# A change to a kernel

A Trainium2 kernel in Tile for eight cores. Each change is traced through the code before it is run; then its result is given, and at the end why.

## The inputs

From the reference program:

~~~python
D_MODEL = 1024
BATCH = 1
SEQ = 1024
DEPTH = 1
CHUNK = 64
LEFT_CHUNKS = 8
BAND = LEFT_CHUNKS + 1
N_MEM = 256
D_MIX = D_MODEL
ATT_HEADS = 8
ATT_HEAD_DIM = 64
D_ATT = ATT_HEADS * ATT_HEAD_DIM
CONV_GROUPS = 8
CONV_GROUP_DIM = 64
D_CONV = CONV_GROUPS * CONV_GROUP_DIM
CONV_W = 3
MAX_REL = 256
N_REL = 2 * MAX_REL + 1
D_IN_PROJ = 3 * D_ATT + 3 * D_CONV
X_HEADS = 4
X_HEAD_DIM = 128
D_X = X_HEADS * X_HEAD_DIM
N_EXPERTS = 32
TOP_K = 4
D_FF = D_MODEL
SWIGLU_LIMIT = 7.0
SWIGLU_ALPHA = 1.702
EXPERT_BLOCK = 128
EPS = 1e-6
NEG_INF = -1e30
kernel_name = "hybrid_chunk_attn_shortconv_memxattn_moe"
_drawn_inputs = setup_float32
def setup_float32(seed: int = 0) -> dict:
    key = jax.random.key(0)
    ks = jax.random.split(key, 26)
    f32 = jnp.float32
    def nrm(k, shape, scale):
        return jax.random.normal(k, shape, f32) * scale
    def gain(k, shape):
        return 1.0 + 0.1 * jax.random.normal(k, shape, f32)
    L = DEPTH
    return {
        "x": nrm(ks[0], (BATCH, SEQ, D_MODEL), 1.0),
        "mem": nrm(ks[1], (BATCH, N_MEM, D_MODEL), 1.0),
        "norm_mix_g": gain(ks[2], (L, D_MODEL)),
        "w_in": nrm(ks[3], (L, D_MODEL, D_IN_PROJ), D_MODEL ** -0.5),
        "q_norm_g": gain(ks[4], (L, ATT_HEAD_DIM)),
        "k_norm_g": gain(ks[5], (L, ATT_HEAD_DIM)),
        "rel_bias": nrm(ks[6], (L, ATT_HEADS, N_REL), 0.5),
        "conv_w": nrm(ks[7], (L, CONV_W, D_CONV), 0.5),
        "out_norm_a_g": gain(ks[8], (L, D_ATT)),
        "out_norm_b_g": gain(ks[9], (L, D_CONV)),
        "w_out": nrm(ks[10], (L, D_MIX, D_MODEL), D_MIX ** -0.5),
        "norm_xattn_g": gain(ks[11], (L, D_MODEL)),
        "norm_mem_g": gain(ks[12], (L, D_MODEL)),
        "w_xq": nrm(ks[13], (L, D_MODEL, D_X), D_MODEL ** -0.5),
        "w_xkv": nrm(ks[14], (L, D_MODEL, 2 * D_X), D_MODEL ** -0.5),
        "xq_norm_g": gain(ks[15], (L, X_HEAD_DIM)),
        "xk_norm_g": gain(ks[16], (L, X_HEAD_DIM)),
        "w_xo": nrm(ks[17], (L, D_X, D_MODEL), D_X ** -0.5),
        "norm_ffn_g": gain(ks[18], (L, D_MODEL)),
        "w_router": nrm(ks[19], (L, D_MODEL, N_EXPERTS), D_MODEL ** -0.5),
        "b_router": nrm(ks[20], (L, N_EXPERTS), 0.01),
        "w_gate_up": nrm(ks[21], (L, N_EXPERTS, D_MODEL, 2 * D_FF), D_MODEL ** -0.5),
        "b_gate_up": nrm(ks[22], (L, N_EXPERTS, 2 * D_FF), 0.02),
        "w_down": nrm(ks[23], (L, N_EXPERTS, D_FF, D_MODEL), D_FF ** -0.5),
        "b_down": nrm(ks[24], (L, N_EXPERTS, D_MODEL), 0.02),
    }
def setup_float32(seed=0):
    import zlib
    import numpy as np
    out = dict(_drawn_inputs(seed))
    spreads = {}
    factors = {'b_gate_up': 6.836, 'b_down': 7.877}
    for name, (base, spread) in spreads.items():
        noise = np.random.default_rng([zlib.crc32(name.encode()), seed]).standard_normal(out[name].shape)
        drawn = base * np.exp(spread * noise) if base else spread * noise
        out[name] = __import__('jax').numpy.asarray(drawn.astype(out[name].dtype))
    for name, factor in factors.items():
        out[name] = (out[name] * factor).astype(out[name].dtype)
    return out
def setup_inputs():
    return {k: jnp.asarray(v).astype(jnp.bfloat16) for k, v in setup_float32(0).items()}
~~~

## The kernel

This version passes the check below. Parts that the changes do not touch are left out, as marked.

~~~python
import concourse.bass as bass
from concourse import mybir
from concourse.libnrt import PhysicalAddress, logical_to_physical_core_id
from concourse.replica_groups import get_dma_mask_from_physical
BF = mybir.dt.bfloat16
F32 = mybir.dt.float32
H = mybir.dt.float16
I32 = mybir.dt.int32
U32 = mybir.dt.uint32
ALL = ("core_a", "core_b", "hbm")
A = mybir.AluOpType
AF = mybir.ActivationFunctionType
AX = mybir.AxisListType
GROUPS = [list(range(8))]
EPS = 1e-6
C = 256
NE = 4
def input_shard_spec():
    return {
        "x": (None, ALL, None),
        "rel_bias": (None, ALL, None),
        "conv_w": (None, None, ALL),
        "w_xkv": (None, None, ALL),
        "w_gate_up": (None, ALL, None, None),
        "b_gate_up": (None, ALL, None),
        "w_down": (None, ALL, None, None),
        "b_down": (None, ALL, None),
    }
def kernel(tc, ins, outs):
    nc = tc.nc
    V, S, PE, G = nc.vector, nc.scalar, nc.tensor, nc.gpsimd
# ... lines 32 to 37 left out
    dr = stack.enter_context(tc.tile_pool(name="dr", bufs=1, space=bass.MemoryType.DRAM))
    p1 = ExitStack()
    a = p1.enter_context(tc.sbuf_pool(name="a", bufs=1))
    b2 = p1.enter_context(tc.sbuf_pool(name="b2", bufs=2))
    ps = p1.enter_context(tc.psum_pool(name="ps", bufs=2))
    R2 = 10
    S.add_instruction(mybir.InstLoadActFuncSet(act_func_set_id=6, name=nc.get_next_instruction_name(), engine=mybir.EngineType.Activation))
    x_own = a.tile([128, 1024], BF, name="x_own")
    nc.sync.dma_start(out=x_own[:], in_=ins["x"][0])
    pid = nc.sync.partition_id()
    w_in_b = a.tile([128, 8, 384], BF, name="w_in_b", tag="w8")
# ... lines 49 to 52 left out
    gm_b = a.tile([128, 2, 8], BF, name="gm_b")
    for i, nm in enumerate(("norm_mix_g", "norm_mem_g")):
        nc.sync.dma_start(out=gm_b[:, i, :], in_=ins[nm][0].rearrange("(p k) -> p k", p=128))
    ones_f = top.tile([128, 128], F32, name="ones_f")
    V.memset(ones_f[:], 1.0)
    ident = top.tile([128, 128], BF, name="ident")
    ident_h = top.tile([128, 128], H, name="ident_h")
    G.affine_select(out=ident_h[:], in_=ones_f[:], pattern=[[-1, 128]], compare_op=A.is_equal, fill=0.0, base=0, channel_multiplier=1)
    G.tensor_copy(ident[:], ident_h[:])
    epst = top.tile([128, 1], F32, name="epst")
    V.memset(epst[:], EPS)
    def rstd(pool, src, scale, name, shape, eps=None, dt=F32, bufs=2):
        t = pool.tile(shape, F32, name=name + "_ln", tag="rs_ln" + str(shape), bufs=1)
        r = pool.tile(shape, dt, name=name + "_rs", tag="rs_rs" + str(shape) + str(dt), bufs=bufs)
        S.activation(t[:], src, AF.Ln, bias=(epst if eps is None else eps)[0:shape[0], :], scale=scale)
        S.activation(r[:], t[:], AF.Exp, scale=-0.5)
        return r
    def transpose_to(dst, src_t, evac, tag="tp"):
        tp = ps.tile([128, 8, 128], H, name="tp", tag="tp")
        for k in range(8):
            PE.transpose(tp[:, k, :], src_t[:, k::8], ident_h[:])
        evac(dst, tp)
    junk = a.tile([128, 1024], H, name="junk")
    hT2 = [a.tile([128, 8, 4, 128], H, name=f"hT{i}", tag=f"hTh{i}") for i in range(2)]
    hTo = b2.tile([128, 8, 128], H, name="hTo", tag="r2", bufs=R2)
    ss = a.tile([128, 2], F32, name="ss")
    S.activation(junk[:, 0:512], x_own[:, 0:512], AF.Square, accum_out=ss[:, 0:1])
    V.scalar_tensor_tensor(junk[:, 512:1024], x_own[:, 512:1024], 1.0, x_own[:, 512:1024], A.mult, A.mult, accum_out=ss[:, 1:2])
    ssum = a.tile([128, 1], F32, name="ssum")
    V.tensor_tensor(ssum[:], ss[:, 0:1], ss[:, 1:2], A.add)
    rx = rstd(b2, ssum[:], 1.0 / 1024, "rx", [128, 1])
    xn = b2.tile([128, 1024], H, name="xn", tag="r2", bufs=R2)
    V.tensor_scalar(xn[:], x_own[:], rx[:], None, A.mult)
    for i in range(2):
        tp = ps.tile([128, 8, 128], H, name="tp", tag="tp")
        for k in range(4):
            PE.transpose(tp[:, k, :], xn[:, 4 * i + k::8], ident_h[:])
        (V.tensor_copy if i == 0 else S.copy)(hTo[:, 4 * i:4 * i + 4, :], tp[:, 0:4, :])
    with tc.collective(replica_groups=GROUPS, shared_outs=[hT2[0][:], hT2[1][:]], sems=2) as cc:
        for i in range(2):
# ... lines 93 to 97 left out
    NOSYNC = mybir.DependencyInfo(mybir.DependencyClass.NoSync, mybir.DependencyReason.SCHED_ONLY)
    def later(i):
        tc.add_manual_dep(i.ins, trig.name, NOSYNC, reason="issue order")
    warm = ps.tile([128, 512], F32, name="warm", tag="mm")
    for _ in range(16):
        PE.matmul(warm[:], lhsT=ident_h[:], rhs=xn[:, 0:512], start=True, stop=True)
    anti = top.tile([128, 128], BF, name="anti")
    G.affine_select(out=anti[:], in_=ones_f[:], pattern=[[1, 128]], compare_op=A.is_equal, fill=0.0, base=-127, channel_multiplier=1)
    ustrict = top.tile([128, 128], BF, name="ustrict")
    G.affine_select(out=ustrict[:], in_=ones_f[:], pattern=[[1, 128]], compare_op=A.is_gt, fill=0.0, base=0, channel_multiplier=-1)
    ones_bf = top.tile([128, 128], BF, name="ones_bf")
    V.memset(ones_bf[:], 1.0)
    ones128 = top.tile([128, 128], BF, name="ones128")
    V.memset(ones128[:], 1.0 / 128)
    blk64 = top.tile([128, 128], BF, name="blk64")
# ... lines 113 to 115 left out
    blk512 = top.tile([128, 128], BF, name="blk512")
# ... lines 117 to 119 left out
    epsy = top.tile([128, 1], F32, name="epsy")
    V.memset(epsy[0:64, :], EPS)
    V.memset(epsy[64:128, :], EPS / 4096)
    iota_c = top.tile([128, C], F32, name="iota_c")
    G.iota(iota_c[:], [[1, C]], base=0, channel_multiplier=0, allow_small_or_imprecise_dtypes=True)
    iota_b = top.tile([128, C], BF, name="iota_b")
    G.tensor_copy(iota_b[:], iota_c[:])
    trash = top.tile([128, 2], F32, name="trash")
    G.iota(trash[:], [[128, 2]], base=1024, channel_multiplier=1, allow_small_or_imprecise_dtypes=True)
    info = top.tile([128, 8, NE, 5], BF, name="info")
# ... lines 130 to 132 left out
    scan01 = top.tile([128, NE, 8], F32, name="scan01")
    V.memset(scan01[:], 1.0)
    V.memset(scan01[:, :, 0:1], 0.0)
    def scale_rows(eng, dst, w, g, n):
        for k in range(n):
            eng.tensor_scalar(dst[:, k, :], w[:, k, :], g[:, k:k + 1], None, A.mult)
    ext = nc.dram_tensor("ext_bias", [768], BF)
# ... lines 140 to 143 left out
    for i in range(2):
        t = b2.tile([128, 1024], BF, name=f"mem{i}", tag="r2", bufs=R2)
# ... lines 146 to 148 left out
    w_xkv_b = b2.tile([128, 8, 128], BF, name="w_xkv_b", tag="r2", bufs=R2)
    later(G.memset(w_xkv_b[0:1, 0, 0:1], 0.0))
    nc.sync.dma_start(out=w_xkv_b[:], in_=ins["w_xkv"][0].rearrange("(p k) c -> p k c", p=128))
    par_b = a.tile([128, 24], BF, name="par_b")
    later(G.memset(par_b[:], 0.0))
# ... lines 154 to 161 left out
    bias = a.tile([128, 5, 128], BF, name="bias")
    later(G.memset(bias[0:1, :, 0:1], 0.0))
    nc.sync.dma_start(out=bias[:], in_=bass.AP(ext, 0, [[1, 128], [128, 5], [1, 128]]))
    par = a.tile([128, 24], F32, name="par")
    g_x, g_o, gqk, gxf, cw = par[:, 0:8], par[:, 8:16], par[:, 16:17], par[:, 17:19], par[:, 19:22]
    bguf = top.tile([128, NE, 16], F32, name="bguf")
    def after(dst, src):
        G.tensor_copy(dst, src)
    w_xq_b = a.tile([128, 8, 512], BF, name="w_xq_b", tag="w8")
    wo = ins["w_out"][0].rearrange("(h r p) n -> h p r n", h=2, p=64)
    w_xo = a.tile([128, 4, 1024], BF, name="w_xo", tag="w8b")
    x3 = top.tile([128, 1024], F32, name="x3")
    h3 = top.tile([128, 1024], H, name="h3")
    bdn = top.tile([128, NE, 8], BF, name="bdn")
    NQ = 4
    CW = 1024 // NQ
    zbufs = [dr.tile([1280, CW], BF, name=f"zbuf{i}") for i in range(NQ)]
    hbuf = dr.tile([1024, 1024], H, name="hbuf")
    zero = a.tile([128, 512], BF, name="zero")
    later(G.memset(zero[:], 0.0))
    wgu_t, wdn_t = [None] * NE, [None] * NE
    def after_act(dst, src):
        S.copy(dst, src)
    def load_gu(e, pool, tag, gate=None, after=after, dyn=None, n=8):
        wg = wgu_t[e] if n < 0 else pool.tile([128, 8, 2048], BF, name=f"wgu{e}", tag=tag)
        ks = range(n) if n > 0 else range(8 + n, 8)
        if gate is not None:
            for k in ks:
                after(wg[0:1, k, 0:1], gate)
        if dyn is None:
            src = ins["w_gate_up"][0, e].rearrange("(p k) n -> p k n", p=128)
        else:
            src = ins["w_gate_up"][0, bass.ds(dyn, 1)].rearrange("o (p k) n -> p (o k) n", p=128)
        for k in ks:
            nc.sync.dma_start(out=wg[:, k, :], in_=src[:, k, :])
        wgu_t[e] = wg
        return wg
    def load_dn(e, pool, tag, gate=None, after=after, dyn=None, n=4):
        wd = wdn_t[e] if n < 0 else pool.tile([128, 8, 1024], BF, name=f"wdn{e}", tag=tag)
        ks = range(0, 2 * n, 2) if n > 0 else range(8 + 2 * n, 8, 2)
        if gate is not None:
            for k in ks:
                after(wd[0:1, k, 0:1], gate)
        if dyn is None:
            src = ins["w_down"][0, e].rearrange("(p k) n -> p k n", p=128)
        else:
            src = ins["w_down"][0, bass.ds(dyn, 1)].rearrange("o (p k) n -> p (o k) n", p=128)
        for k in ks:
            nc.sync.dma_start(out=wd[:, k:k + 2, :], in_=src[:, k:k + 2, :])
        wdn_t[e] = wd
        return wd
    gz = a.tile([128, 1], F32, name="gz")
    V.tensor_scalar(gz[:], hTo[:, 7, 0:1], 0.0, None, A.mult)
    gm = a.tile([128, 2, 8], F32, name="gm")
    V.tensor_scalar(gm[:].rearrange("p i k -> p (i k)"), gm_b[:].rearrange("p i k -> p (i k)"), gz[:], None, A.add)
    g_mix, g_mem = gm[:, 0, :], gm[:, 1, :]
    w_in = a.tile([128, 8, 384], H, name="w_in", tag="w6")
    w_xkv = a.tile([128, 8, 128], H, name="w_xkv")
    scale_rows(V, w_in, w_in_b, g_mix, 8)
    mss = a.tile([128, 2], F32, name="mss")
# ... lines 222 to 226 left out
    g_ffn = a.tile([128, 1024], BF, name="g_ffn")
    later(G.memset(g_ffn[0:1, 0:1], 0.0))
    g_xb = a.tile([128, 1024], BF, name="g_xb")
    later(G.memset(g_xb[0:1, 0:1], 0.0))
    nc.sync.dma_start(out=g_xb[:], in_=bass.AP(ins["norm_xattn_g"], 0, [[0, 128], [1, 1024]]))
    nc.sync.dma_start(out=g_ffn[:], in_=bass.AP(ins["norm_ffn_g"], 0, [[0, 128], [1, 1024]]))
    w_r = a.tile([128, 8, 32], BF, name="w_r")
    later(G.memset(w_r[0:1, 0, 0:1], 0.0))
    nc.sync.dma_start(out=w_r[:], in_=ins["w_router"][0].rearrange("(p k) c -> p k c", p=128))
    b_r = a.tile([128, 32], BF, name="b_r")
    later(G.memset(b_r[0:1, 0:1], 0.0))
    nc.sync.dma_start(out=b_r[:], in_=bass.AP(ins["b_router"], 0, [[0, 128], [1, 32]]))
    G.dma_start(out=bguf[:], in_=ins["b_gate_up"][0].rearrange("e (p c) -> p e c", p=128))
    gk = a.tile([128, 1], F32, name="gk")
    V.tensor_scalar(gk[:], hT2[1][:, 0, 0, 0:1], 0.0, None, A.mult)
    qn = b2.tile([128, 1024], H, name="qn", tag="r2", bufs=R2)
    kn = b2.tile([128, 1024], H, name="kn", tag="r2", bufs=R2)
    vcg = b2.tile([128, 1024], H, name="vcg", tag="r2", bufs=R2)
    bgs = b2.tile([128, 1024], H, name="bgs", tag="r2", bufs=R2)
    u = a.tile([128, 1026], H, name="u")
    cdiag = a.tile([128, 3, 128], H, name="cdiag")
    vtok = b2.tile([128, 8, 128], H, name="vtok", tag="r2", bufs=R2)
    yT = a.tile([128, 1024], H, name="yT")
    AB = [ps.tile([128, 2, 512], F32, name="AB", tag="big") for _ in range(2)]
    Cc = [ps.tile([128, 512], F32, name="Cc", tag="mm") for _ in range(2)]
    def proj(kh, hf, ms=(2, 0, 1)):
        for m in ms:
            dst = {0: AB[hf][:, 0, :], 1: AB[hf][:, 1, :], 2: Cc[hf][:]}[m]
            for k in range(4):
                PE.matmul(dst, lhsT=w_in[:, 4 * kh + k, m * 128:(m + 1) * 128], rhs=hT2[kh][:, 4 * hf:4 * hf + 4, k, :], start=kh == 0 and k == 0, stop=kh == 1 and k == 3, skip_group_check=True)
    HF = [slice(hf * 512, hf * 512 + 512) for hf in range(2)]
    hi = slice(64, 128)
    msqs, rs, hms, sps, pts, pTs, yps = {}, {}, [], {}, {}, {}, {}
    def square(hf):
        sq = b2.tile([128, 512], BF, name="sq", tag="sq")
        S.activation(sq[:], AB[hf][:, 0, :], AF.Square)
        msqs[hf] = sq
    def meansq_r(hf):
        rs[hf] = rstd(b2, rs[hf][:], 1.0, "rqk", [128, 512], bufs=1)
    def meansq(hf, r=True):
        msq = ps.tile([128, 512], F32, name="msq", tag="tp")
        PE.matmul(msq[:], lhsT=blk64[:], rhs=msqs[hf][:], start=True, stop=True)
        rs[hf] = msq
        if r:
            meansq_r(hf)
    def evac_b(hf):
        S.copy(bgs[hi, HF[hf]], Cc[hf][0:64, :])
    def evac_v(hf):
        V.tensor_copy(vcg[:, HF[hf]], AB[hf][:, 1, :])
    def evac_u(hf):
        V.scalar_tensor_tensor(u[hi, 2 + hf * 512:514 + hf * 512], Cc[hf][hi, :], 1.0 / 64, vcg[hi, HF[hf]], A.mult, A.mult)
    def evac_qk(hf):
        V.scalar_tensor_tensor(qn[0:64, HF[hf]], AB[hf][0:64, 0, :], gqk[0:64, :], rs[hf][0:64, :], A.mult, A.mult)
        V.scalar_tensor_tensor(kn[0:64, HF[hf]], AB[hf][hi, 0, :], gqk[hi, :], rs[hf][hi, :], A.mult, A.mult)
    def vtr(hf):
        tp = ps.tile([128, 8, 128], H, name="tpv", tag="tp")
        for i in range(4):
            tb = 4 * hf + i
            PE.transpose(tp[:, i, :], vcg[:, tb * 128:(tb + 1) * 128], ident_h[:])
        V.tensor_copy(vtok[:, 4 * hf:4 * hf + 4, 0:64], tp[:, 0:4, 0:64])
    def mem_sq(i):
        S.activation(junk[:], ms_t[i][:], AF.Square, bias=gz[:], accum_out=mss[:, i:i + 1])
    def mem_norm():
        mrs = rstd(b2, mss[:], 1.0 / 1024, "rm", [128, 2])
        for i in range(2):
            hm = b2.tile([128, 1024], H, name="hm", tag="r2", bufs=R2)
            V.tensor_scalar(hm[:], ms_t[i][:], mrs[:, i:i + 1], None, A.mult)
            hms.append(hm)
    def nkj(b):
        nk = min(b, 4) + 1
        return nk, 5 - nk
    def scores(b):
        nk, j0 = nkj(b)
        if b == 1:
            sp = (sps["t"], 512)
        else:
            t = ps.tile([128, 512], F32, name="sp2", tag="tp") if b == 2 else ps.tile([128, 1024], F32, name="sp", tag="big")
            sps["t"] = t
            sp = (t, 0)
        t, o = sp
        sps[b] = sp
        q_b = qn[:, b * 128:(b + 1) * 128]
        at = lambda j, n=1: t[:, o + (j - j0) * 128:o + (j - j0 + n) * 128]
        for j in range(j0, 5):
            first = (j - j0) % 4 == 0
            PE.matmul(at(j), lhsT=bias[:, 4 - j, :], rhs=anti[:], start=first, stop=False, skip_group_check=True)
        kb = (b - nk + 1) * 128
        n1 = min(nk, 4)
        PE.matmul(at(j0, n1), lhsT=q_b, rhs=kn[:, kb:kb + n1 * 128], start=False, stop=True, skip_group_check=True)
        if nk == 5:
            PE.matmul(at(4), lhsT=q_b, rhs=kn[:, b * 128:(b + 1) * 128], start=False, stop=True, skip_group_check=True)
    def soft(b):
        nk, j0 = nkj(b)
        t, o = sps[b]
        src = t[:, o:o + nk * 128]
        negm = b2.tile([128, 1], F32, name="negm", tag="negm", bufs=3)
        V.tensor_reduce(negm[:], src, AX.X, A.max, negate=True)
        pt = b2.tile([128, 640], H, name="pt", tag="pt", bufs=3)
        S.activation(pt[:, 0:nk * 128], src, AF.Exp, bias=negm[:])
        pts[b] = pt
    def ptr(b):
        nk, j0 = nkj(b)
        tp = ps.tile([128, 1024], H, name="tpp", tag="tp")
        for j in range(nk):
            PE.transpose(tp[:, j * 128:(j + 1) * 128], pts[b][:, j * 128:(j + 1) * 128], ident_h[:])
        pT = b2.tile([128, 640], H, name="pT", tag="pT")
        V.tensor_copy(pT[:, 0:nk * 128], tp[:, 0:nk * 128])
        pTs[b] = pT
    def pv(b):
        nk, j0 = nkj(b)
        yp = ps.tile([128, 128], F32, name="yp", tag="mm")
        for j in range(nk):
            PE.matmul(yp[:], lhsT=vtok[:, b - nk + 1 + j, :], rhs=pTs[b][:, j * 128:(j + 1) * 128], start=j == 0, stop=j == nk - 1)
        yps[b] = yp
    def fin_l(b):
        ld = b2.tile([64, 128], F32, name="ld", tag="ld")
        S.activation(ld[:], yps[b][hi, :], AF.Ln)
        S.activation(ld[:], ld[:], AF.Exp, scale=-1.0)
        sps[b] = ld
    def fin(b):
        V.tensor_tensor(yT[0:64, b * 128:(b + 1) * 128], yps[b][0:64, :], sps[b][:], A.mult)
    def conv(hf):
        cvp = ps.tile([128, 512], F32, name="cvp", tag="tp")
        for w in range(3):
            PE.matmul(cvp[:], lhsT=cdiag[:, w, :], rhs=u[:, hf * 512 + w:hf * 512 + w + 512], start=w == 0, stop=w == 2)
        V.tensor_tensor(yT[hi, HF[hf]], cvp[hi, :], bgs[hi, HF[hf]], A.mult)
    hmT = [b2.tile([128, 8, 128], H, name=f"hmT{i}", tag="r2", bufs=R2) for i in range(2)]
    kvm = a.tile([128, 256], H, name="kvm")
    def mem_tr(i, hf):
        tp = ps.tile([128, 8, 128], H, name="tph", tag="tp")
        for k in range(4):
            PE.transpose(tp[:, k, :], hms[i][:, 4 * hf + k::8], ident_h[:])
        S.copy(hmT[i][:, 4 * hf:4 * hf + 4, :], tp[:, 0:4, :])
    def mem_kv(i):
        kvp = ps.tile([128, 128], F32, name="kvp", tag="mm")
        for k in range(8):
            PE.matmul(kvp[:], lhsT=w_xkv[:, k, :], rhs=hmT[i][:, k, :], start=k == 0, stop=k == 7)
        S.copy(kvm[:, i * 128:(i + 1) * 128], kvp[:])
    att = ExitStack()
    att.enter_context(tc.manual_schedule(engines={PE.engine, V.engine, S.engine}))
    V.memset(qn[64:128, :], 0.0)
    V.memset(kn[64:128, :], 0.0)
    V.memset(u[0:64, :], 0.0)
    V.memset(u[64:128, 0:2], 0.0)
    V.memset(vtok[:, :, 64:128], 1.0)
    proj(0, 0)
    proj(1, 0)
    mem_sq(0)
    evac_b(0)
    square(0)
    proj(0, 1, (2,))
    meansq(0)
    evac_v(0)
    V.tensor_scalar(par[:], par_b[:], gk[:], None, A.add)
    V.tensor_scalar(gqk[0:64, :], gqk[0:64, :], 0.125, None, A.mult)
    evac_u(0)
    mem_sq(1)
    proj(0, 1, (0, 1))
    evac_qk(0)
    V.memset(bias[0:64, 0, 0:64], -1e30)
    V.memset(bias[64:128, 4, 64:128], -1e30)
    proj(1, 1)
    mem_norm()
    evac_b(1)
    square(1)
    vtr(0)
    scores(0)
    scores(1)
    meansq(1, False)
    soft(0)
    meansq_r(1)
    evac_v(1)
    soft(1)
    ptr(0)
    evac_u(1)
    ptr(1)
    evac_qk(1)
    pv(0)
    scores(2)
    pv(1)
    fin_l(0)
    soft(2)
    fin(0)
    scores(3)
    vtr(1)
    for w in range(3):
        G.tensor_scalar(cdiag[:, w, :], ident_h[:], cw[:, w:w + 1], None, A.mult)
    G.tensor_tensor(w_xkv[:], w_xkv_b[:], g_mem.unsqueeze(2).to_broadcast([128, 8, 128]), A.mult)
    w_out = []
    for n in range(2):
        t = a.tile([128, 8, 512], BF, name=f"w_out{n}", tag=f"hTh{n}")
        after(t[0:1, 0, 0:1], w_xq_b[0:1, 0, 0:1])
        after(t[64:65, 0, 0:1], w_xq_b[64:65, 0, 0:1])
        for q in range(2):
            nc.sync.dma_start(out=t[64 * q:64 * q + 64, :, :], in_=wo[q][:, :, n * 512:(n + 1) * 512])
        w_out.append(t)
    for b in range(3, 8):
        fin_l(b - 2)
        soft(b)
        ptr(b - 1)
        fin(b - 2)
        if b < 7:
            scores(b + 1)
        pv(b - 1)
        if b == 4 or b == 5:
            conv(b - 4)
        if b < 7:
            mem_tr((b - 3) // 2, (b - 3) % 2)
        if b == 5:
            mem_kv(0)
        if b == 7:
            mem_kv(1)
        if b == 7:
            kva = a.tile([128, 8, 256], H, name="kva")
            with tc.collective(replica_groups=GROUPS, shared_outs=[kva[:]], sems=1) as cc:
                inc = cc.remote_dma_broadcast_einops(kva[:], kvm[:], remote_sem=cc.sems[0], repeat="R p f -> S p R f")
                cc.wait_inc(cc.sems[0], inc, acquire=[kva[:]])
            load_gu(0, wpool, "wguA", w_out[1][0:1, 0, 0:1])
    ptr(7)
    fin_l(6)
    fin(6)
    pv(7)
    fin_l(7)
    fin(7)
    att.close()
    gx = a.tile([128, 1], F32, name="gx")
    V.tensor_scalar(gx[:], gxf[:, 0:1], gxf[:, 1:2], 128.0 ** -0.5, A.mult, A.mult)
    knx = a.tile([128, 4, 256], H, name="knx")
    vx = a.tile([128, 8, 128], H, name="vx")
    def memory_keys():
        ksq = b2.tile([128, 4, 256], BF, name="ksq", tag="r2", bufs=R2)
        S.activation(ksq[:], kva[:, 0:4, :], AF.Square)
        for i in range(2):
            kms = ps.tile([128, 512], F32, name="kms", tag="mm")
            PE.matmul(kms[:], lhsT=ones128[:], rhs=ksq[:, 2 * i:2 * i + 2, :], start=True, stop=True)
            r = rstd(b2, kms[:], 1.0, "rk", [128, 512], bufs=1)
            V.tensor_tensor(knx[:, 2 * i:2 * i + 2, :].rearrange("p h m -> p (h m)"), kva[:, 2 * i:2 * i + 2, :].rearrange("p h m -> p (h m)"), r[:], A.mult)
        tp = ps.tile([128, 8, 128], H, name="tpx", tag="tp")
        for hh in range(4):
            for i in range(2):
                PE.transpose(tp[:, hh * 2 + i, :], kva[:, 4 + hh, i * 128:(i + 1) * 128], ident_h[:])
        V.tensor_copy(vx[:], tp[:])
        return ksq[:, 2:4, :]
    Y = a.tile([128, 8, 128], H, name="Y")
    with tc.collective(replica_groups=GROUPS, shared_outs=[Y[:]], sems=1) as cc:
        inc = cc.remote_dma_broadcast_einops(Y[:], yT[:].rearrange("p (s t) -> p s t", s=8), remote_sem=cc.sems[0], rearrange="R p S t -> S p R t")
        cc.wait_inc(cc.sems[0], inc, acquire=[Y[:]])
    warm = ps.tile([128, 2, 512], F32, name="warm2", tag="big")
    def keep_warm(rhs, n):
        for _ in range(n):
            PE.matmul(warm[:, 0, :], lhsT=(ident if rhs.dtype == BF else ident_h)[:], rhs=rhs, start=True, stop=True)
    keep_warm(memory_keys(), 9)
    ysq = b2.tile([128, 8, 128], BF, name="ysq", tag="r2", bufs=R2)
    V.tensor_tensor(ysq[:, 0:4, :], Y[:, 0:4, :], Y[:, 0:4, :], A.mult)
    S.activation(ysq[:, 4:8, :], Y[:, 4:8, :], AF.Square)
    gateY = Y[0:1, 0, 0:1]
    load_gu(1, wpool, "wguB", gateY)
# ... lines 484 to 488 left out
    for i in range(NQ):
        nc.sync.dma_start(out=zbufs[i][:].rearrange("(k p) n -> p k n", p=128), in_=zero[:, 0:CW].unsqueeze(1).to_broadcast([128, 10, CW]))
    yms = ps.tile([128, 128], F32, name="yms", tag="mm")
    for rr in range(8):
        PE.matmul(yms[:], lhsT=blk512[:], rhs=ysq[:, rr, :], start=rr == 0, stop=rr == 7)
    ry = rstd(b2, yms[:], 1.0, "ry", [128, 128], epsy, dt=F32)
    Yn = b2.tile([128, 8, 128], H, name="Yn", tag="r2", bufs=R2)
    mix = ps.tile([128, 2, 512], F32, name="mix", tag="big")
# ... lines 497 to 503 left out
    x2 = b2.tile([128, 1024], F32, name="x2", tag="r4", bufs=1)
    xg32 = b2.tile([128, 1024], F32, name="xg32", tag="xg32", bufs=1)
    def norm_rows(res, nm, gain, dst, copy):
        s1 = b2.tile([128, 2], F32, name=nm + "s2", tag="nrs2")
        for n in range(2):
            h = slice(n * 512, (n + 1) * 512)
            S.activation(junk[:, h], res[:, n, :], AF.Square, accum_out=s1[:, n:n + 1])
            V.tensor_tensor(xg32[:, h], res[:, n, :], gain[:, h], A.mult)
        st = b2.tile([128, 1], F32, name=nm + "s", tag="nrs")
        V.tensor_scalar(st[:], s1[:, 0:1], 1.0 / 1024, EPS, A.mult, A.add)
        r = rstd(b2, s1[:, 1:2], 1.0 / 1024, nm, [128, 1], st)
        V.tensor_scalar(dst[:, 0:512], xg32[:, 0:512], r[:], None, A.mult)
        S.activation(dst[:, 512:1024], xg32[:, 512:1024], AF.Copy, scale=r[:])
        V.tensor_copy(copy[:].rearrange("p (n d) -> p n d", n=2), res[:])
    h2 = b2.tile([128, 1024], H, name="h2", tag="r2", bufs=R2)
    norm_rows(mix, "r2", g_xb, h2, x2)
    h2T = b2.tile([128, 8, 128], H, name="h2T", tag="r2", bufs=R2)
    def split_copy(d, t):
        V.tensor_copy(d[:, 0:4, :], t[:, 0:4, :])
        S.copy(d[:, 4:8, :], t[:, 4:8, :])
    transpose_to(h2T, h2, split_copy)
    xqp = ps.tile([128, 512], F32, name="xqp", tag="mm")
# ... lines 526 to 528 left out
    x2p = a.tile([128, 2, 1024], BF, name="x2p", tag="w6")
    G.tensor_copy(x2p[:, 0, :], x2[:])
    G.tensor_tensor(x2p[:, 1, :], x2[:], x2p[:, 0, :], A.subtract)
    qsq = a.tile([128, 4], F32, name="qsq")
    qx = a.tile([128, 4, 128], H, name="qx")
# ... lines 534 to 536 left out
    for hh in range(4):
        S.activation(junk[:, hh * 128:(hh + 1) * 128], xqp[:, hh * 128:(hh + 1) * 128], AF.Square, accum_out=qsq[:, hh:hh + 1])
    rq = rstd(b2, qsq[:], 1.0 / 128, "rq", [128, 4])
    tp = ps.tile([128, 8, 128], H, name="tpq", tag="tp")
    for hh in range(4):
        PE.transpose(tp[:, hh, :], qx[:, hh, :], ident_h[:])
    qxT = a.tile([128, 4, 128], H, name="qxT")
    V.tensor_scalar(qxT[:], tp[:, 0:4, :], gx[:], None, A.mult)
    sx = ps.tile([128, 4, 256], F32, name="sx", tag="big")
    px = b2.tile([128, 4, 256], H, name="px", tag="r2", bufs=R2)
    mx = a.tile([128, 4], F32, name="mx")
    dx = a.tile([128, 4], F32, name="dx")
    rdx = a.tile([128, 4], F32, name="rdx")
    tp = ps.tile([128, 8, 128], H, name="tpm", tag="tp")
    pxT = b2.tile([128, 8, 128], H, name="pxT", tag="r2", bufs=R2)
    ox = ps.tile([128, 4, 128], F32, name="ox", tag="mm")
    oxT = a.tile([128, 4, 128], H, name="oxT")
# ... lines 554 to 556 left out
    for hh in range(4):
        V.tensor_reduce(mx[:, hh:hh + 1], sx[:, hh, :], AX.X, A.max, negate=True)
        V.tensor_tensor(mx[:, hh:hh + 1], mx[:, hh:hh + 1], rq[:, hh:hh + 1], A.mult)
        S.activation(px[:, hh, :], sx[:, hh, :], AF.Exp, bias=mx[:, hh:hh + 1], scale=rq[:, hh:hh + 1], accum_out=dx[:, hh:hh + 1])
    for hh in range(4):
        V.reciprocal(rdx[:, hh:hh + 1], dx[:, hh:hh + 1])
        V.tensor_scalar(px[:, hh, :], px[:, hh, :], rdx[:, hh:hh + 1], None, A.mult)
        for i in range(2):
            PE.transpose(tp[:, hh * 2 + i, :], px[:, hh, i * 128:(i + 1) * 128], ident_h[:])
        (V.tensor_copy if hh % 2 == 0 else S.copy)(pxT[:, 2 * hh:2 * hh + 2, :], tp[:, 2 * hh:2 * hh + 2, :])
    for hh in range(4):
        for i in range(2):
            PE.matmul(ox[:, hh, :], lhsT=vx[:, hh * 2 + i, :], rhs=pxT[:, hh * 2 + i, :], start=i == 0, stop=i == 1)
        (V.tensor_copy if hh % 2 == 1 else S.copy)(oxT[:, hh, :], ox[:, hh, :])
    xo = ps.tile([128, 2, 512], F32, name="xo", tag="big")
    for n in range(2):
# ... lines 573 to 577 left out
    gates = top.tile([128, 8, NE], F32, name="gates")
    gall = top.tile([128, 8, NE], F32, name="gall")
    with tc.collective(replica_groups=GROUPS, shared_outs=[hbuf[:], gall[:]], sems=2) as cc:
        inc = cc.remote_dma_broadcast_einops(hbuf[:], h3[:], remote_sem=cc.sems[0], repeat="R p f -> S (R p) f")
        cc.wait_inc(cc.sems[0], inc, acquire=[hbuf[:]])
        h3T = b2.tile([128, 8, 128], H, name="h3T", tag="r2", bufs=R2)
        transpose_to(h3T, h3, split_copy)
        lgp = ps.tile([128, 32], F32, name="lgp", tag="mm")
        for k in range(8):
            PE.matmul(lgp[:], lhsT=h3T[:, k, :], rhs=w_r[:, k, :], start=k == 0, stop=k == 7)
        lg = a.tile([128, 32], F32, name="lg")
        V.tensor_tensor(lg[:], lgp[:], b_r[:], A.add)
        t8 = a.tile([128, 8], F32, name="t8")
        V.max(t8[:], lg[:])
        nm8 = a.tile([128, 1], F32, name="nm8")
        V.tensor_scalar(nm8[:], t8[:, 0:1], -1.0, None, A.mult)
        ex = a.tile([128, 32], F32, name="ex")
        S.activation(ex[:], lg[:], AF.Exp, bias=nm8[:])
        gmr = a.tile([128, 32], F32, name="gmr")
        gs = a.tile([128, 1], F32, name="gs")
        V.scalar_tensor_tensor(gmr[:], lg[:], t8[:, 3:4], ex[:], A.is_ge, A.mult, accum_out=gs[:])
        V.reciprocal(gs[:], gs[:])
        V.tensor_scalar(gates[:].rearrange("p s e -> p (s e)"), gmr[:], gs[:], None, A.mult)
        inc = cc.remote_dma_broadcast_einops(gall[:], gates[:], remote_sem=cc.sems[1], rearrange="R p S e -> S p R e")
        cc.wait_inc(cc.sems[1], inc, acquire=[gall[:]])
    gsent = top.tile([128, 1], F32, name="gsent")
# ... lines 604 to 610 left out
    for i in range(2):
        for lst, nm in ((gT, "gt"), (sT, "st"), (lT, "lt")):
            t = m1.tile([128, C], BF, name=f"{nm}{i}")
            G.memset(t[:], 0.0)
            lst.append(t)
        t = m1.tile([128, 8, C], BF, name=f"yTe{i}")
# ... lines 617 to 619 left out
    NB = C // 128
# ... lines 621 to 623 left out
    bdnf = m1.tile([128, NE, 8], F32, name="bdnf")
    V.tensor_copy(bdnf[:], bdn[:])
    V.tensor_scalar(bguf[:, :, 1::2], bguf[:, :, 1::2], 1.0, None, A.add)
    msk = m1.tile([128, 8, NE], BF, name="msk")
    V.tensor_scalar(msk[:], gall[:], 0.0, None, A.is_gt)
    mflat = msk[:].rearrange("p r e -> p (r e)")
    rt = psr.tile([128, 512], F32, name="rt")
# ... lines 631 to 634 left out
    tot = m1.tile([128, NE, 8], F32, name="tot")
    V.tensor_copy(tot[:], totp.rearrange("p r e -> p e r"))
    incl = m1.tile([128, NE, 8], F32, name="incl")
    V.tensor_tensor_scan(incl[:].rearrange("p e r -> p (e r)"), scan01[:].rearrange("p e r -> p (e r)"), tot[:].rearrange("p e r -> p (e r)"), 0.0, A.mult, A.add)
    pcnt = m1.tile([1, 1], I32, name="pcnt")
    pmax = m1.tile([1, 1], F32, name="pmax")
# ... lines 641 to 645 left out
    base = m1.tile([128, NE, 8], F32, name="base")
# ... lines 647 to 652 left out
    ghi = m1.tile([128, 8, NE], F32, name="ghi")
    V.tensor_copy(ghi[:], info[:, :, :, 3])
    V.tensor_tensor(info[:, :, :, 4], gall[:], ghi[:], A.subtract)
    def slot_tables(e, pool, idp, sfx="", pos=pos):
        oh = ohp.tile([128, 8, C], BF, name="oh", tag="oh")
# ... lines 658 to 662 left out
        idf5 = pool.tile([128, NB, 5], F32, name="idf5", tag="idf5")
        V.tensor_copy(idf5[:].rearrange("p b c -> p (b c)"), idp)
        tok = pool.tile([128, NB], F32, name="tok", tag="tok")
        V.tensor_tensor(tok[:], idf5[:, :, 0], idf5[:, :, 1], A.add)
        idg = pool.tile([128, NB], U32, name="idg", tag=f"idg{e}{sfx}")
        V.tensor_copy(idg[:], tok[:])
        inv = pool.tile([128, NB], F32, name="inv", tag="inv")
# ... lines 670 to 672 left out
        ids = pool.tile([128, NB], U32, name="ids", tag=f"ids{e}{sfx}")
        V.tensor_copy(ids[:], inv[:])
        gsl = pool.tile([128, NB], F32, name="gsl", tag=f"gsl{e}{sfx}")
# ... lines 676 to 678 left out
    def gather(idg, bk, pool, bufs=4, tag="xg"):
        xg = pool.tile([128, 1024], H, name="xg", tag=tag, bufs=bufs)
        gathered.append(G.indirect_dma_start(out=xg[:], out_offset=None, in_=hbuf[:], in_offset=bass.IndirectOffsetOnAxis(ap=idg[:, bk:bk + 1], axis=0)))
        return xg
    def behind_gather(dst, src):
        cp = G.tensor_copy(dst, src)
        tc.add_manual_dep(cp.ins, gathered[-1].ins.name, NOSYNC, reason="issue order")
    def load_x(xg_l, psm, behind=None):
        xgT = m2.tile([128, 8, C], BF, name="xgT", tag="xgT")
        for bk in range(NB):
            xg = xg_l[bk]
            tp = psm.tile([128, 8, 128], H, name="tpe", tag="tp")
            for k in range(8):
                t = PE.transpose(tp[:, k, :], xg[:, k::8], ident_h[:])
                if behind is not None and k == 0:
                    tc.add_manual_dep(t.ins, behind[0].ins.name, NOSYNC, reason="issue order")
            (V.tensor_copy if bk % 2 == 1 and behind is None else S.copy)(xgT[:, :, bk * 128:(bk + 1) * 128], tp[:])
        return xgT
    def gate_up(e, j, wg, xgT, actT, psm, dyn=True):
        gl = psm.tile([128, 2, C], F32, name="gl", tag="gl", bufs=3)
        p = (lambda ap: ap.shape_from_register(rP[e])) if dyn else (lambda ap: ap)
        v = (lambda ap: ap.shape_from_register(rV[e])) if dyn else (lambda ap: ap)
        sc = (lambda ap: ap.shape_from_register(rS[e])) if dyn else (lambda ap: ap)
        for half in range(2):
            for k in range(8):
                lhsT = wg[:, k, 2 * j + half::16] if dyn else wg[:, k, :].rearrange("p (c s) -> p c s", s=16)[:, :, bass.ds(j * 2 + half, 1)].rearrange("p c s -> p (c s)")
                mm = PE.matmul(p(gl[:, half, :]), lhsT=lhsT, rhs=p(xgT[:, k, :]), start=k == 0, stop=k == 7)
        i = j % 2 if dyn else 0
        gt, st, lt = gT[i], sT[i], lT[i]
        bg, bl = [bguf[:, e, 2 * j + h:2 * j + h + 1] if dyn else bguf[:, e, bass.ds(j * 2 + h, 1)] for h in range(2)]
        act = actT[:, j, :] if dyn else actT[:, bass.ds(j, 1), :].rearrange("p j c -> p (j c)")
        V.tensor_scalar(v(gt[:]), v(gl[:, 0, :]), bg, 7.0, A.add, A.min)
        S.activation(sc(st[:]), sc(gt[:]), AF.Silu, scale=1.702)
        V.tensor_scalar(v(lt[:]), v(gl[:, 1, :]), bl, 8.0, A.add, A.min)
        return mm, V.scalar_tensor_tensor(act, lt[:], -6.0, st[:], A.max, A.mult)
    def down(e, m, wd, actT, yt, psm, dyn=True):
        yp = psm.tile([128, C], F32, name="ype", tag="ype")
        p = (lambda ap: ap.shape_from_register(rP[e])) if dyn else (lambda ap: ap)
        v = (lambda ap: ap.shape_from_register(rV[e])) if dyn else (lambda ap: ap)
        for j in range(8):
            lhsT = wd[:, j, m * 128:(m + 1) * 128] if dyn else wd[:, j, bass.ds(m * 128, 128)]
            PE.matmul(p(yp[:]), lhsT=lhsT, rhs=p(actT[:, j, :]), start=j == 0, stop=j == 7)
        y, bd = (yt[:, m, :], bdnf[:, e, m:m + 1]) if dyn else (yt[:, bass.ds(m, 1), :].rearrange("p m c -> p (m c)"), bdnf[:, e, bass.ds(m, 1)])
        V.tensor_scalar(v(y), v(yp[:]), 1.0 / 1.702, bd, A.mult, A.add)
    NM = 8 // NQ
    SYNC = mybir.DependencyInfo(mybir.DependencyClass.Sync, mybir.DependencyReason.DATA)
    writes = [[] for _ in range(NQ)]
    def rows():
        return m2.tile([128, 1024], BF, name="yr", tag="yr", bufs=3)
    def put(tab, yt, qs, psm, free=True, yrs=None):
        idg, ids, gsl = tab
        new = {q: [] for q in qs}
        for bk in range(NB):
            tp = psm.tile([128, 8, 128], BF, name="tpy", tag="tp")
            yr = rows() if yrs is None else yrs[bk]
            m0, m1_ = qs[0] * NM, (qs[-1] + 1) * NM
            for m in range(m0, m1_):
                PE.transpose(tp[:, m, :], yt[:, m, bk * 128:(bk + 1) * 128], ident[:])
            S.activation(yr[:, m0 * 128:m1_ * 128], tp[:, m0:m1_, :].rearrange("p m d -> p (m d)"), AF.Copy, scale=gsl[:, bk:bk + 1])
            for q in qs:
                w = G.indirect_dma_start(out=zbufs[q][:], out_offset=bass.IndirectOffsetOnAxis(ap=ids[:, bk:bk + 1], axis=0), in_=yr[:, q * CW:(q + 1) * CW], in_offset=None, compute_op=A.add, bounds_check=1279, oob_is_err=True)
                if not free:
                    continue
                for p_ in writes[q]:
                    tc.add_manual_dep(w.ins, p_.name, SYNC, reason="adds of an earlier expert to these rows")
# ... lines 744 to 753 left out
    def load_regs(e, engs, src=None):
        cn = cnt[0:1, e:e + 1]
        if src is not None:
            cnl = m1.tile([1, 1], I32, name="cnl")
            V.tensor_scalar(c3[:, 1:2], src, 0.0, None, A.mult)
            V.tensor_tensor(cnl[:], cn, c3[:, 1:2], A.add)
            cn = cnl[:]
# ... lines 761 to 770 left out
    if True:
        if True:
# ... lines 773 to 775 left out
            with none.Else():
                posx = m1.tile([128, NE, 8], F32, name="posx")
                V.tensor_copy(posx[:], pos[:])
                rot = m1.tile([128, 16], F32, name="rot")
                def rotate(parts):
                    n = parts[0].shape[1:]
                    tv = rot[:, 0:n[0]]
                    V.tensor_copy(tv, parts[0])
                    for i in range(NE - 1):
                        V.tensor_copy(parts[i], parts[i + 1])
                    V.tensor_copy(parts[NE - 1], tv)
                with tc.For_i(0, npass):
                    V.tensor_scalar(posx[:], posx[:], float(-C), None, A.add)
                    with tc.For_i(0, NE) as ex_i:
# ... lines 790 to 793 left out
                        actT = m2.tile([128, 8, C], BF, name="actT", tag="actT")
# ... lines 795 to 809 left out
    wm = psm.tile([128, 512], F32, name="wm", tag="ype")
    def keep_busy(n, cols):
        for _ in range(n):
            PE.matmul(wm[:, 0:cols], lhsT=ident_h[:], rhs=h3[:, 0:cols], start=True, stop=True)
    c3 = m1.tile([1, 2], F32, name="c3")
    V.tensor_scalar(c3[:, 0:1], tabs[0][2][0:1, 0:1], 0.0, 3.0, A.mult, A.add)
    cnt = m1.tile([1, NE], I32, name="cnt")
# ... lines 817 to 829 left out
    for e in range(NE):
        actT = m2.tile([128, 8, C], BF, name="actT", tag="actT")
# ... lines 832 to 854 left out
    zr = wpool.tile([128, 2, NQ, 8, CW], BF, name="zr", tag="wguB")
    zin, rall = [zr[:, 0, q] for q in range(NQ)], [zr[:, 1, q] for q in range(NQ)]
    e = NE - 1
    res = m1.tile([128, 1024], BF, name="res")
    yrs = [rows() for _ in range(NB)]
    with tc.collective(replica_groups=GROUPS, shared_outs=[*zin, *rall], sems=2 * NQ + 2) as cc:
        for q in range(NQ):
# ... lines 862 to 866 left out
            inc = cc.remote_dma_broadcast_einops(zin[q], zbufs[q][0:1024, :], remote_sem=cc.sems[q], rearrange="R (S p) f -> S p R f", sizes={"S": 8}, local_sem=cc.sems[2 * NQ + 1])
            for trig in list(nc.cur_bb.bb.instructions)[n0:]:
                for p_ in writes[q]:
                    tc.add_manual_dep(trig, p_.name, SYNC, reason="every block of the last expert")
            cc.wait_inc(cc.sems[q], inc, acquire=[zin[q]])
        for q in range(NQ):
            cols = slice(q * CW, (q + 1) * CW)
            fp = psm.tile([128, CW], F32, name="fp", tag="ype")
# ... lines 875 to 877 left out
        for arm in tc.SwitchCoreId([mybir.EngineType.Pool, mybir.EngineType.SP], n=128):
# ... lines 879 to 881 left out
            for q in range(NQ):
                cols = slice(q * CW, (q + 1) * CW)
                if rank != 0:
                    to = PhysicalAddress.from_phys(phys[0], node_id=arm.node_id_4)
                    cc.remote_dma(rall[q][:, rank, :], res[:, cols], remote_sem=cc.sems[NQ + q], pid=to.pnc, routing_id=to.rid, dma_engine_mask=masks[rank], local_sem=cc.sems[2 * NQ])
                else:
                    nc.sync.dma_start(out=out[0][0:128, cols], in_=res[:, cols])
                    cc.wait_inc(cc.sems[NQ + q], sum(m.bit_count() for m in masks[1:]), acquire=[rall[q]])
# ... lines 890 to 895 left out
~~~

## The check

Each version is built for the chip and then run in the instruction-level simulator with its race detector on. The run must end, and the outputs must be finite and agree with the reference within bounds. A version can fail by a data race, a semaphore race, a deadlock, NaN or inf, wrong values, a read of memory that it has not written, or a refusal by the build. The simulator fills memory that was never written with NaN and refuses most reads of bytes that still belong to an earlier tile. Tile gives a tile its slot at its first write; tiles of one tag take their slots in the order in which the code first writes them, while other ready work may be reordered; a deadlock over slots is found when the kernel is built.

## Change 1, to the kernel above

~~~diff
--- before.py
+++ after.py
@@ -261,14 +261,19 @@
         sq = b2.tile([128, 512], BF, name="sq", tag="sq")
         S.activation(sq[:], AB[hf][:, 0, :], AF.Square)
         msqs[hf] = sq
-    def meansq_r(hf):
-        rs[hf] = rstd(b2, rs[hf][:], 1.0, "rqk", [128, 512], bufs=1)
+    def meansq_l(hf):
+        msq = rs[hf]
+        rs[hf] = b2.tile([128, 512], F32, name="rqk", tag="rs_rs[128, 512]dt.float32", bufs=1)
+        S.activation(rs[hf][:], msq[:], AF.Ln, bias=epst[:])
+    def meansq_e(hf):
+        S.activation(rs[hf][:], rs[hf][:], AF.Exp, scale=-0.5)
     def meansq(hf, r=True):
         msq = ps.tile([128, 512], F32, name="msq", tag="tp")
         PE.matmul(msq[:], lhsT=blk64[:], rhs=msqs[hf][:], start=True, stop=True)
         rs[hf] = msq
         if r:
-            meansq_r(hf)
+            meansq_l(hf)
+            meansq_e(hf)
     def evac_b(hf):
         S.copy(bgs[hi, HF[hf]], Cc[hf][0:64, :])
     def evac_v(hf):
@@ -299,8 +304,11 @@
         nk, j0 = nkj(b)
         if b == 1:
             sp = (sps["t"], 512)
+            sps["t01"] = sps["t"]
+        elif b == 3:
+            sp = (sps["t01"], 0)
         else:
-            t = ps.tile([128, 512], F32, name="sp2", tag="tp") if b == 2 else ps.tile([128, 1024], F32, name="sp", tag="big")
+            t = ps.tile([128, 512], F32, name="sp2", tag="mm") if b == 2 else ps.tile([128, 1024], F32, name="sp", tag="big")
             sps["t"] = t
             sp = (t, 0)
         t, o = sp
@@ -315,12 +323,18 @@
         PE.matmul(at(j0, n1), lhsT=q_b, rhs=kn[:, kb:kb + n1 * 128], start=False, stop=True, skip_group_check=True)
         if nk == 5:
             PE.matmul(at(4), lhsT=q_b, rhs=kn[:, b * 128:(b + 1) * 128], start=False, stop=True, skip_group_check=True)
-    def soft(b):
+    def red(b):
         nk, j0 = nkj(b)
         t, o = sps[b]
         src = t[:, o:o + nk * 128]
         negm = b2.tile([128, 1], F32, name="negm", tag="negm", bufs=3)
         V.tensor_reduce(negm[:], src, AX.X, A.max, negate=True)
+        pts[b] = negm
+    def ex(b):
+        nk, j0 = nkj(b)
+        t, o = sps[b]
+        src = t[:, o:o + nk * 128]
+        negm = pts[b]
         pt = b2.tile([128, 640], H, name="pt", tag="pt", bufs=3)
         S.activation(pt[:, 0:nk * 128], src, AF.Exp, bias=negm[:])
         pts[b] = pt
@@ -329,6 +343,10 @@
         tp = ps.tile([128, 1024], H, name="tpp", tag="tp")
         for j in range(nk):
             PE.transpose(tp[:, j * 128:(j + 1) * 128], pts[b][:, j * 128:(j + 1) * 128], ident_h[:])
+        pTs[b] = tp
+    def evac_p(b):
+        nk, j0 = nkj(b)
+        tp = pTs[b]
         pT = b2.tile([128, 640], H, name="pT", tag="pT")
         V.tensor_copy(pT[:, 0:nk * 128], tp[:, 0:nk * 128])
         pTs[b] = pT
@@ -345,11 +363,14 @@
         sps[b] = ld
     def fin(b):
         V.tensor_tensor(yT[0:64, b * 128:(b + 1) * 128], yps[b][0:64, :], sps[b][:], A.mult)
-    def conv(hf):
+    cvs = {}
+    def conv_mm(hf):
         cvp = ps.tile([128, 512], F32, name="cvp", tag="tp")
         for w in range(3):
             PE.matmul(cvp[:], lhsT=cdiag[:, w, :], rhs=u[:, hf * 512 + w:hf * 512 + w + 512], start=w == 0, stop=w == 2)
-        V.tensor_tensor(yT[hi, HF[hf]], cvp[hi, :], bgs[hi, HF[hf]], A.mult)
+        cvs[hf] = cvp
+    def conv_ev(hf):
+        V.tensor_tensor(yT[hi, HF[hf]], cvs[hf][hi, :], bgs[hi, HF[hf]], A.mult)
     hmT = [b2.tile([128, 8, 128], H, name=f"hmT{i}", tag="r2", bufs=R2) for i in range(2)]
     kvm = a.tile([128, 256], H, name="kvm")
     def mem_tr(i, hf):
@@ -393,22 +414,40 @@
     scores(0)
     scores(1)
     meansq(1, False)
-    soft(0)
-    meansq_r(1)
+    scores(2)
+    red(0)
+    ex(0)
     evac_v(1)
-    soft(1)
+    red(1)
+    ex(1)
+    evac_u(1)
     ptr(0)
-    evac_u(1)
+    scores(3)
+    meansq_l(1)
+    red(2)
+    ex(2)
+    meansq_e(1)
+    evac_p(0)
     ptr(1)
+    red(3)
+    ex(3)
+    evac_p(1)
+    pv(0)
+    ptr(2)
+    fin_l(0)
     evac_qk(1)
-    pv(0)
-    scores(2)
     pv(1)
-    fin_l(0)
-    soft(2)
+    evac_p(2)
+    ptr(3)
     fin(0)
-    scores(3)
+    fin_l(1)
+    fin(1)
+    pv(2)
+    evac_p(3)
+    scores(4)
     vtr(1)
+    pv(3)
+    conv_mm(0)
     for w in range(3):
         G.tensor_scalar(cdiag[:, w, :], ident_h[:], cw[:, w:w + 1], None, A.mult)
     G.tensor_tensor(w_xkv[:], w_xkv_b[:], g_mem.unsqueeze(2).to_broadcast([128, 8, 128]), A.mult)
@@ -420,23 +459,30 @@
         for q in range(2):
             nc.sync.dma_start(out=t[64 * q:64 * q + 64, :, :], in_=wo[q][:, :, n * 512:(n + 1) * 512])
         w_out.append(t)
-    for b in range(3, 8):
+    for b in range(4, 8):
         fin_l(b - 2)
-        soft(b)
-        ptr(b - 1)
+        red(b)
+        ex(b)
+        if b > 4:
+            ptr(b - 1)
+            evac_p(b - 1)
         fin(b - 2)
         if b < 7:
             scores(b + 1)
-        pv(b - 1)
-        if b == 4 or b == 5:
-            conv(b - 4)
-        if b < 7:
-            mem_tr((b - 3) // 2, (b - 3) % 2)
+        if b > 4:
+            pv(b - 1)
+        if b == 4:
+            conv_ev(0)
+            mem_tr(0, 0)
+            mem_tr(0, 1)
         if b == 5:
+            mem_tr(1, 0)
+            mem_tr(1, 1)
             mem_kv(0)
-        if b == 7:
+            conv_mm(1)
+        if b == 6:
+            conv_ev(1)
             mem_kv(1)
-        if b == 7:
             kva = a.tile([128, 8, 256], H, name="kva")
             with tc.collective(replica_groups=GROUPS, shared_outs=[kva[:]], sems=1) as cc:
                 inc = cc.remote_dma_broadcast_einops(kva[:], kvm[:], remote_sem=cc.sems[0], repeat="R p f -> S p R f")
@@ -444,6 +490,7 @@
             load_gu(0, wpool, "wguA", w_out[1][0:1, 0, 0:1])
     ptr(7)
     fin_l(6)
+    evac_p(7)
     fin(6)
     pv(7)
     fin_l(7)
~~~

### Trace

1. The diff in order.
 - `meansq_r` becomes `meansq_l` and `meansq_e`: Ln from PSUM `msq` into SBUF `rqk`, then Exp in place.
 - `scores`: block 2 moves from tag `tp` to `mm`, and block 3 reuses block 0's two-bank `big` tile at column 0.
 - `soft` becomes `red` and `ex`, with `negm` passed through `pts`.
 - `ptr` and `evac_p` split, with the PSUM tile passed through `pTs`.
 - `conv` becomes `conv_mm` and `conv_ev`, with the result held in `cvs`.
 - The straight-line order up to block 3 is rewritten, and `conv_mm(0)` is placed ahead of the `cdiag` loop.
 - The loop starts at 4; `mem_tr`, `mem_kv`, `conv_*` and the `kva` collective move; `evac_p(7)` is added at the tail.

2. Norm split. `rs[hf]` holds `msq` until `meansq_l` saves it in a local and replaces it with `rqk`. The tile has one buffer; `rs[1]` is first written after `evac_qk(0)`, the last reader of `rs[0]`. The Exp reads what the Ln before it wrote, a tracked dependency on one tile. `epst[:]` is [128, 1] for 128 partitions. If the literal tag string differs from `str(dt)`, the result is one separate 2 KiB tag, not an aliasing. For hf = 0 both halves run back to back. This place is sound.

3. PSUM budget. `tp` has 2 slots of one bank, `mm` 2 of one bank, `big` 2 of two banks: 2 + 2 + 4 = 8 banks. `sp2` is 512 fp32 values, 2 KiB, so it fits an `mm` slot. The total does not change.

4. Can block 3 overwrite live scores? `sps["t01"] = sps["t"]` is set at b = 1, before `scores(2)` replaces `sps["t"]`. Block 0 holds columns 0–127 and block 1 columns 512–767. Block 3 has nk = 4 and j0 = 1, so it writes columns 0–511, the first bank only. `ex(0)` is traced earlier and reads columns 0–127, so the write waits for it. The first bias matmul at j = 1 has `start=True`; the PSUM page of the Trainium skill says this clears the written-bits of the whole bank for the quadrants written. No open group remains in that bank, and block 1 is in the other. The later blocks overwrite where bits are clear, and `q_b` × `kn` accumulates. Block 3 needs `qn` and `kn` tokens 0–511 only, which `evac_qk(0)` wrote. Values hold.

5. Slots of `mm`. `Cc[0]` is last read by `evac_u(0)`, so `scores(2)` can take its slot. `Cc[1]` is freed by `evac_u(1)`, and `pv(0)` takes that. `pv(1)` takes `sp2`'s slot after `ex(2)`, which precedes it. `pv(2)` needs `yp` 0 released by `fin(0)`, and `pv(3)` needs `yp` 1 released by `fin(1)`; both are earlier on VectorE. None of these waits points forward in the manual order.

6. Slots of `tp`. `tpv(0)` and `msq(1)` occupy both. `ptr(0)` takes the former after the copy in `vtr(0)`. `ptr(1)` needs `msq(1)` released by `meansq_l(1)`; before that ScalarE has only `ex(0)` and `ex(1)`, and their inputs are already issued. `ptr(2)` waits for `evac_p(0)`, `ptr(3)` for `evac_p(1)`, `vtr(1)` for `evac_p(2)`, and `conv_mm(0)` for `evac_p(3)`. All precede their waiters in code order.

7. SBUF rotations. The fourth `pt` (block 3) needs `pt` 0, read by `ptr(0)`, already issued. The fourth `negm` needs `ex(0)`. `pT` has two: `evac_p(2)` follows `pv(0)`, and `evac_p(3)` follows `pv(1)`. `ld` 2 follows `fin(0)`. No cycle appears.

8. Does `scores(4)` get a `big` slot? `AB[1]` is last read by `evac_qk(1)`, and `t01` by `ex(3)`; both come earlier. `scores(4)` needs tokens 512–639 of `qn` and `kn`, written by `evac_qk(1)`. `pv(2)` and `pv(3)` read `vtok` blocks 0–3, written by `vtr(0)`, and `vtr(1)` fills the rest before `pv(4)`.

9. What does `conv_mm(0)` read? Its matmul is `lhsT=cdiag[:, w, :], rhs=u[:, hf * 512 + w:...]`. For hf = 0, `u` columns 0–513 come from the memsets and `evac_u(0)`. `cdiag` comes from `cdiag = a.tile([128, 3, 128], H, ...)`, and its only printed writer is `G.tensor_scalar(cdiag[:, w, :], ident_h[:], cw[:, w:w + 1], ...)`.

10. Is that writer ahead of the read? The new text is `pv(3)`, `conv_mm(0)`, then `for w in range(3): G.tensor_scalar(cdiag...)`. Dependencies follow trace order, so the three matmuls have no earlier write of `cdiag` to wait for. The GpSimd writes come after as writes behind a read, and must wait for the matmuls. Moving GpSimd work earlier cannot help, since that edge forbids it. In the old code `conv(0)` ran at b = 4 in the loop, after those writes.

11. Could an omitted line have filled `cdiag`? From its creation to this point the listing has no gap, and the name does not exist before its creation. So w = 0, 1 and 2 each read 128 × 128 fp16 elements that nobody has written under that tile. No slot has been given by a first write either. Whether the builder or the simulator notices, the defect is a read of unwritten memory. Were it let through, the NaN fill would reach `yT` through `conv_ev(0)`.

12. Remaining loop. At b = 4, `ptr(3)` and `pv(3)` are correctly skipped, having run. At b = 5, `pv(4)` and `kvp` take the slots of `yp` 2 and `yp` 3, freed by `fin(2)` and `fin(3)`. `cvp` of half 1 stays live into b = 6, while `tpp` 5 uses the other `tp` slot. `w_xkv` is written before `mem_kv(0)`, and `kvm` is complete after `mem_kv(1)`, ahead of the collective at b = 6. At the tail, `ptr(7)`, `evac_p(7)`, `pv(7)` are in order. `conv_mm(1)` comes after the `cdiag` writes, so only half 0 is affected.

13. Weighing. The score reuse, slot rotations and splits close. The `cdiag` read does not: on every schedule it precedes its only write. The order is fixed by the trace, so the first failure expected is a refused read of never-written bytes. A cycle between the read needing a slot and the write needing the read is the second possibility, and NaN the third. Forecast: failure through the unwritten `cdiag`.

Verdict before the run: it reads memory that it has not written, or goes out of bounds (chance of passing: 3 in 100).

### Result

The version read memory that it had not written, or went out of bounds.

~~~text
concourse.bass_interp.WorkerFailure: Worker process crashed during simulation: 1 (exit code 1), 2 (exit code 1), 3 (exit code 1), 4 (exit code 1), 5 (exit code 1), 6 (exit code 1), 7 (exit code 1), 8 (exit code 1)
Worker 1 raised RuntimeError: Attempt to read data for sbuf tensor cdiag_294 (id: 62) accessed memory that's uninitialized
(The other workers' errors are in this exception's `raised`, and on stderr.)
~~~

## Trying a fix

Steps 9 to 11 of the trace found this fault. The message names `cdiag_294` (id 62), the SBUF tile that `conv_mm(0)` reads as `lhsT` before its three GpSimd writes; 1 to 8 are workers, each with exit code 1. Moving the call behind those writes suffices.

~~~diff
--- before.py
+++ after.py
@@ -448,7 +448,7 @@
     vtr(1)
     pv(3)
-    conv_mm(0)
     for w in range(3):
         G.tensor_scalar(cdiag[:, w, :], ident_h[:], cw[:, w:w + 1], None, A.mult)
+    conv_mm(0)
     G.tensor_tensor(w_xkv[:], w_xkv_b[:], g_mem.unsqueeze(2).to_broadcast([128, 8, 128]), A.mult)
     w_out = []
~~~

The three matmuls now depend on three earlier writes of `cdiag`. Those need only `ident_h` and `par`, the latter already written on VectorE. TensorE keeps its order, because no TensorE instruction lies between the old and new place, so slots do not change. The new wait on GpSimd closes no cycle. `conv_mm(1)` and `w_xkv` already follow their writers. What remains is a fault in the moved collective or softmax order that the first one hid. Chance of passing: 88 in 100.

The patched version passed the check.

The run confirms that the order of these statements was the whole fault: with `conv_mm(0)` behind the loop the check passes, so the rest of change 1 holds under it. The patched version was not run on a chip. The patch cures the fault, adds no order beyond the needed writes before reads, and gives up no part of the change. Stating the `cdiag` loop anywhere after the `V.tensor_scalar` that fills `par` and ahead of `conv_mm(0)` should serve as well.

## Why change 1 failed

Tile derives dependencies from the order in which the code states accesses. A read stated before its operand's only writer has nothing to wait for, and the writer becomes a write behind that read. In the kernel before the change, `conv(0)` was called inside the block loop at b = 4, after the writing loop; that order protected it.

On a chip the matmuls would multiply by whatever bytes `cdiag` held, and `conv_ev(0)` would carry that into `yT`, so the chip is harmed too (not run).

The trace in hindsight. The forecast was right, and by the true cause. Steps 9 to 11 decided it, and they hold. The message settles the doubt left in steps 11 and 13: the build found no slot cycle, and the simulator refused the read before any NaN appeared. The patched version keeps the block 3 reuse of `t01` and the rotations closed in steps 4 to 8, and it passed the check with them. No deciding step rested on left-out lines.

To carry over. When a change to Tile code moves a read earlier or a write later, check for each operand of the read that every write whose value it needs, on whatever engine, is still stated before it.
